# A change to a kernel

A Trainium2 kernel in raw Bass. Each change is traced through the code before it is run; then its result is given, and at the end why.

## The inputs

From the reference program:

~~~python
D_MODEL = 1024
BATCH = 1
SEQ = 512
DEPTH = 1
CHUNK = 64
N_META = 16
N_PAD = CHUNK - N_META
EPS = 1e-6
SSD_EXPAND = 2
SSD_D_INNER = SSD_EXPAND * D_MODEL
SSD_HEAD_DIM = 64
SSD_N_HEADS = SSD_D_INNER // SSD_HEAD_DIM
SSD_N_GROUPS = 8
SSD_HEADS_PER_GROUP = SSD_N_HEADS // SSD_N_GROUPS
SSD_D_STATE = 128
SSD_CONV_W = 4
SSD_CONV_DIM = SSD_D_INNER + 2 * SSD_N_GROUPS * SSD_D_STATE
SC_WIDTH = D_MODEL
SC_CONV_W = 3
N_BRANCH = 2
PEER_HEADS = 8
PEER_N_KEYS = 128
PEER_N_EXPERTS = PEER_N_KEYS * PEER_N_KEYS
PEER_D_KEY = 256
PEER_HALF = PEER_D_KEY // 2
PEER_TOPK = 16
PEER_BLOCK = CHUNK
PROJ_SIZES = (
    SSD_D_INNER,
    SSD_D_INNER,
    SSD_N_GROUPS * SSD_D_STATE,
    SSD_N_GROUPS * SSD_D_STATE,
    SSD_N_HEADS,
    SC_WIDTH,
    SC_WIDTH,
    SC_WIDTH,
    N_BRANCH * D_MODEL,
)
PROJ_TOTAL = sum(PROJ_SIZES)
N_HEADS_A = 8
N_KV_A = 2
HEAD_DIM_A = 64
WINDOW = 128
BLOCK = 128
N_HEADS_B = 8
QK_NOPE = 64
QK_ROPE = 32
V_DIM_B = 64
Q_LORA = 256
def setup_inputs(seed=0):
    out = dict(first_inputs(seed))
    for name, value in second_inputs(seed + 1).items():
        if name != "x":
            out[name + "_2"] = value
    return out
def setup_inputs(seed=0):
    import zlib
    import numpy as np
    out = dict(_drawn_inputs(seed))
    spreads = {}
    factors = {'ssd_conv_b': 3.0,
     'ssd_d': 3.41,
     'q_a_norm_2': 8.0,
     'kv_a_norm_2': 5.047,
     'post_norm_mix_2': 10.119,
     'pre_norm_mlp_2': 36.752,
     'post_norm_mlp_2': 52.94,
     'sinks_2': 7.207}
    for name, (base, spread) in spreads.items():
        noise = np.random.default_rng([zlib.crc32(name.encode()), seed]).standard_normal(out[name].shape)
        drawn = base * np.exp(spread * noise) if base else spread * noise
        out[name] = __import__('jax').numpy.asarray(drawn.astype(out[name].dtype))
    for name, factor in factors.items():
        out[name] = (out[name] * factor).astype(out[name].dtype)
    return out
~~~

## The kernel

This version passes the check below. Parts that the changes do not touch are left out, as marked.

~~~python
from collections import namedtuple
from contextlib import ExitStack
from itertools import accumulate
import concourse.bass as bass
import numpy as np
from concourse import mybir
F32 = mybir.dt.float32
BF16 = mybir.dt.bfloat16
I32 = mybir.dt.int32
U32 = mybir.dt.uint32
ALU = mybir.AluOpType
ACT = mybir.ActivationFunctionType
AX = mybir.AxisListType.X
ds = bass.ds
P = 128
D = 1024
KD = D // P
S = 512
NT = S // P
TT = 2
TOK = TT * P
# ... lines 22 to 33 left out
HEADS, HDIM, GROUPS, STATE = 32, 64, 8, 128
HPG = HEADS // GROUPS
GW = HPG * HDIM
CONV_TAPS, SC_TAPS = 4, 3
# ... lines 38 to 47 left out
PH, NKEY, TOPK = 8, 128, 16
SLOTS = PH * TOPK
# ... lines 50 to 57 left out
Small = namedtuple("Small", "mix_gain mix2_gain mlp_gain ssd_gain sc_taps head_rows latent_gain sink pos freq count far")
# ... lines 59 to 67 left out
    def link(self, ins):
        self.mark(ins)
        self.wait()
# ... lines 71 to 74 left out
def _program(nc, t, out, top):
# ... lines 76 to 102 left out
    def sbuf(ctx, name, shape, dt=F32):
        return ctx.enter_context(nc.sbuf_tensor(unique(name), shape, dt))
    def psum(ctx, name, shape, dt=F32):
        return ctx.enter_context(nc.psum_tensor(unique(name), shape, dt))
    small = Small(
# ... lines 108 to 112 left out
        count=sbuf(top, "count16", [P, TOPK]), far=sbuf(top, "far", [P, 2, P]))
    small_in, mix_gain_in = sem("small_in", keep=True), sem("mix_gain_in", keep=True)
    ident = sbuf(top, "ident", [P, P])
    identb = sbuf(top, "identb", [P, P], BF16)
    upper = sbuf(top, "upper", [P, P])
    ones = sbuf(top, "ones", [P, P])
    hidden = sbuf(top, "hidden", [P, P], BF16)
    eps = sbuf(top, "eps", [P, 1])
    const_init, const_ready = sem("const_init"), sem("const_ready")
    with nc.Block() as block:
        @block.gpsimd
        def _(pool):
            pool.memset(ident[:], 0.0).then_inc(const_init, 1)
            pool.memset(identb[:], 0.0).then_inc(const_init, 1)
            pool.memset(upper[:], 1.0).then_inc(const_init, 1)
            pool.memset(hidden[:], 0.0).then_inc(const_init, 1)
            pool.memset(ones[:], 1.0).then_inc(const_init, 1)
            pool.memset(eps[:], EPS).then_inc(const_init, 1)
            pool.memset(small.far[:], 0.0).then_inc(const_init, 1)
# ... lines 132 to 134 left out
            for m in (ident, identb):
# ... lines 136 to 139 left out
            pool.affine_select(out=hidden[:], in_=hidden[:], compare_op=ALU.is_ge, fill=NEG, base=0,
                               pattern=[[1, P]], channel_multiplier=-1).then_inc(const_ready, 1)
            pool.affine_select(out=small.far[:, 0, :], in_=small.far[:, 0, :], compare_op=ALU.is_gt, fill=FAR, base=0,
                               pattern=[[1, P]], channel_multiplier=-1).then_inc(const_ready, 1)
            pool.affine_select(out=small.far[:, 1, :], in_=small.far[:, 1, :], compare_op=ALU.is_ge, fill=FAR, base=0,
# ... lines 145 to 150 left out
    def norm_turn(tag, src, gain, dst, off, load=None, meta=None, row_gain_dram=None, keep=None, turn=True,
                  bg=None, ahead=(), constants=(), ready=None, room=None):
        n_tiles = src.shape[1]
        with ExitStack() as ctx:
# ... lines 155 to 164 left out
            scale = sbuf(ctx, tag + "scale", [P, n_tiles + 1])
# ... lines 166 to 176 left out
            parts = [(src[:, i, :], normed[:, i, :], i, P) for i in range(n_tiles)]
# ... lines 178 to 180 left out
            def _(sp):
# ... lines 182 to 184 left out
                if load is not None:
                    for i in range(n_tiles):
                        sp.dma_start(src[:, i, :], load[i * P:(i + 1) * P, :]).then_inc(loaded[i], 16)
# ... lines 188 to 307 left out
    bg = Experts(nc, t, sem, experts, block, ident)
    chosen_ready = sem("chosen_ready", keep=True)
    first = ExitStack()
    with first:
# ... lines 312 to 331 left out
        def block_one(half, buffers, lend, bg, plans):
# ... lines 333 to 337 left out
            with ExitStack() as ctx:
# ... lines 339 to 341 left out
                with ExitStack() as mixed:
# ... lines 343 to 359 left out
                    scan(frame, (ident, identb, upper, ones, hidden, eps),
# ... lines 361 to 401 left out
    def mix_two(first, T, seen, now, plan, per, prepared=None):
# ... lines 403 to 405 left out
        with ExitStack() as ctx:
# ... lines 407 to 448 left out
            attend(frame, (ident, identb, hidden), small, qaT, qbT, seen, outA, outB, first, T, now, per,
# ... lines 450 to 461 left out
    def mlp_two(first, T, now, plan, output=None, coming=None, adding=None):
# ... lines 463 to 507 left out
    nc, t, sem, sbuf, psum, block, enter, leave, leave_sync = frame
# ... lines 509 to 519 left out
        bank = [psum(ctx, f"product{i}", [P, 512]) for i in range(4)]
# ... lines 521 to 679 left out
def scan(frame, consts, z, xs, xs_meta, bt, bt_meta, bf, cf, dt, state, rows, half, bg, gating=None):
    nc, t, sem, sbuf, psum, block, enter, leave, leave_sync = frame
    ident, identb, upper, ones, hidden, eps = consts
    M = 0 if half else META
    C = TT + (M > 0)
    N = GROUPS * TT
# ... lines 686 to 691 left out
    with ExitStack() as ctx:
# ... lines 693 to 707 left out
        ssq = sbuf(ctx, "y_ssq", [P, N])
        root = sbuf(ctx, "y_root", [P, N])
        scale = sbuf(ctx, "y_scale", [P, N])
# ... lines 711 to 750 left out
        def _(act):
# ... lines 752 to 760 left out
            for src, dst in ((totals[:, :, 0, :], from_start), (totals[:, :, 1, :], whole)):
                for x, y_ in each(src, dst):
# ... lines 763 to 773 left out
            for q in range(N + 2):
                if bg:
                    bg.diagonals(act, SETS_S + SETS_Q * q)
                if q < N:
# ... lines 778 to 790 left out
            act.wait_ge(squared, N)
# ... lines 792 to 798 left out
        def _(dve):
# ... lines 800 to 869 left out
            for q in range(N + 1):
                if q < N:
# ... lines 872 to 886 left out
                if q % QUAD == 1 and q // QUAD + 1 < N // QUAD:
# ... lines 888 to 899 left out
        def _(pe):
# ... lines 901 to 908 left out
            def begin(q):
# ... lines 910 to 917 left out
                pe.matmul(seg[q % 2][:], identb[:], hidden[:].unsqueeze(1).to_broadcast([P, HPG, P]),
# ... lines 919 to 941 left out
            for q in range(N + 1):
                if q + 1 < N and not bg:
                    begin(q + 1)
                if q < N and gating:
# ... lines 946 to 952 left out
                if q < N:
# ... lines 954 to 968 left out
                if q + 1 < N and bg:
# ... lines 970 to 974 left out
class Experts:
# ... lines 976 to 980 left out
    def __init__(self, nc, t, sem, ctx, block, ident):
# ... lines 982 to 994 left out
        self.halves = []
# ... lines 996 to 1006 left out
    def start(self, half, u, h, chosen, weight, ready):
        self.halves.append((u, h, weight))
# ... lines 1009 to 1025 left out
    def plan(self, n):
        self.base, self.goal = self.goal, min(self.goal + n, UNITS * len(self.halves))
# ... lines 1028 to 1052 left out
    def activate(self, act, n=UNITS):
        while self.active < TT * len(self.halves):
# ... lines 1055 to 1061 left out
    def use(self, dve, n):
        for n in range(self.done, min(self.done + n, self.goal)):
            half, dot, m, at = self.place(n)
            u, h, weight = self.halves[half]
# ... lines 1066 to 1093 left out
        ins = dve.tensor_tensor(h, h, u, ALU.add)
# ... lines 1095 to 1105 left out
def merge(frame, ident, uT, z, yT, gates, vT, h, small, half, bg):
    nc, t, sem, sbuf, psum, block, enter, leave, leave_sync = frame
# ... lines 1108 to 1111 left out
    before_c, own = slice(C0 - SC_TAPS + 1, C0 + TOK), slice(C0, C0 + TOK)
    with ExitStack() as ctx:
# ... lines 1114 to 1145 left out
        def _(sp):
            enter(sp)
            for n, src in enumerate(sources):
# ... lines 1149 to 1154 left out
                sp.dma_start(dst, src).then_inc(landed[n % 2], 16)
            leave_sync(sp)
        @block.tensor
        def _(pe):
# ... lines 1159 to 1166 left out
            for i in range(0, 2 if own_gates else 0):
                for s in range(2):
                    pe.wait_ge(landed[s], i * 16 + 16)
                    for q in range(2):
                        pe.wait_ge(gates_used, i * 4 + (2 * s + q + 1))
                        for j in range(2):
                            c = (2 * q + j) * P
                            for k in range(KD):
                                ins = pe.matmul(turned[2 * s + q][:, j, :], slab[s][:, k, c:c + P], uT[:, k, own],
# ... lines 1176 to 1189 left out
            for n in range(CONV, SSD):
                pe.wait_ge(landed[n % 2], 16 * (n // 2 + 1))
                for q in range(2):
                    conv = (n - CONV) % 3 < 2
                    tiles(r, lambda j, k: slab[n % 2][:, k, (2 * q + j) * P:(2 * q + j + 1) * P],
                          lambda k: uT[:, k, before_c if conv else own], KD, W if conv else TOK)
# ... lines 1196 to 1304 left out
def route(frame, slab_loader, ident, uT, slab, chosen, weight, room, count, bg,
          landed, chosen_ready, keys, keys_in):
    nc, t, sem, sbuf, psum, block, enter, leave, leave_sync = frame
    Q = 2 * PH
    with ExitStack() as ctx:
# ... lines 1310 to 1328 left out
        scores = [psum(ctx, f"scores{i}", [P, NT, NKEY]) for i in range(2)]
# ... lines 1330 to 1333 left out
        top_ = kept("pairs_top").rearrange("p (h n) -> p h n", h=PH)
# ... lines 1335 to 1346 left out
        def exponents(act, n):
            _, h0, h1 = CHOICES[n]
            act.wait_ge(centred, n + 1)
            act.activation(top_[:, h0:h1, :], top_[:, h0:h1, :], ACT.Exp).then_inc(exped, 1)
# ... lines 1351 to 1357 left out
        def _(pe):
# ... lines 1359 to 1367 left out
            def score_tile(i, j):
                pe.wait_ge(q_used, i * 8 + (j + 1 + 2))
                pe.wait_ge(scores_used, i * 8 + (j + 1))
                for m in range(TT):
                    ins = pe.matmul(scores[j % 2][:, m, :], qT[j % 2][:, m * P:(m + 1) * P],
# ... lines 1373 to 1394 left out
        def _(act):
# ... lines 1396 to 1401 left out
            def drain_scores(i, j):
                act.wait_ge(scores_done, i * 8 + (j + 1))
                act.wait_ge(searched, i * 8 + (j + 1))
                act.activation(score[j % 2][:], scores[j % 2][:, 0:TT, :], ACT.Copy).then_inc(scores_used, 1)
# ... lines 1406 to 1426 left out
        def _(dve):
# ... lines 1428 to 1446 left out
            for i in range(2):
                for j in range(8):
                    dve.wait_ge(scores_used, i * 8 + (j + 1 + 2))
                    own = lambda x: lambda r: x[:, r, (i * 8 + j) * TOPK:(i * 8 + j + 1) * TOPK]
                    sixteen(TT, own(best), own(at_u),
# ... lines 1452 to 1459 left out
            for n, (m, h0, h1) in enumerate(CHOICES):
# ... lines 1461 to 1471 left out
                sixteen(h1 - h0, lambda r: top_[:, h0 + r, :], lambda r: pos[:, h0 + r, :], lambda r: pairs[:, h0 + r, :],
                        lambda r: pairs_rest[:, h0 + r, :])
                top = top_[:, heads, :]
# ... lines 1475 to 1502 left out
                for side in range(2):
# ... lines 1504 to 1511 left out
                    src, width, free = found, TOPK, SLOTS * TOPK
                    while width > 2:
                        width //= 2
                        dst = marks[:, free:free + count_ * width].rearrange("p (s n) -> p s n", n=width)
                        chain.link(dve.tensor_tensor(dst, src[:, :, 0:width], src[:, :, width:], ALU.add))
                        src, free = dst, free + count_ * width
                    chain.link(dve.tensor_tensor(key_no[:, side, slots], src[:, :, 0], src[:, :, 1], ALU.add))
# ... lines 1519 to 1522 left out
                chain.link(dve.tensor_reduce(expsum[:, heads], top, AX, ALU.add))
# ... lines 1524 to 1542 left out
    nc, t, sem, sbuf, psum, block, enter, leave, leave_sync = frame
# ... lines 1544 to 1548 left out
        bank = [psum(ctx, f"in2_product{i}", [P, 512]) for i in range(4)]
        both = [b[:, 0:2 * W].rearrange("p (j n) -> p j n", j=2) for b in bank]
# ... lines 1551 to 1620 left out
def latent_heads(frame, ident, eps, small, constants_in, latent, qbT, kbT, values, first, T, bg):
    nc, t, sem, sbuf, psum, block, enter, leave, leave_sync = frame
# ... lines 1623 to 1630 left out
    with ExitStack() as ctx:
# ... lines 1632 to 1637 left out
        scale = sbuf(ctx, "latent_scale", [P, T, 2])
# ... lines 1639 to 1648 left out
        bank = [psum(ctx, f"lat_bank{i}", [P, 512]) for i in range(4)]
# ... lines 1650 to 1695 left out
        def _(dve):
# ... lines 1697 to 1711 left out
            for i, (quarter, shift) in enumerate(((0.25, np.pi / 2), (0.0, 0.0))):
# ... lines 1713 to 1716 left out
                src = angle[:]
                for c in (C1, C2, C3):
                    chain.link(dve.scalar_tensor_tensor(w, turns[:], -c, src, ALU.mult, ALU.add))
                    src = w
# ... lines 1721 to 1765 left out
        def _(pe):
# ... lines 1767 to 1792 left out
            for n in range(2 * HB):
                if n >= 4:
                    pe.wait_ge(head_used[n % 2], (n - 4) // 2 + 1)
                src = k_tm if n % 2 else q_tm
                for m in range(T):
                    ins = pe.transpose(bank[n % 4][0:QB, m * P:(m + 1) * P], src[:, m, n // 2, :], ident[:])
                ins.then_inc(head_turned, 1)
            leave(pe)
def norm_twice(frame, ident, eps, x, row_gain, room, gain, gain_in, xT, bg, ahead, ready):
    nc, t, sem, sbuf, psum, block, enter, leave, leave_sync = frame
    T = x.shape[1]
    scaled_x = room[:, 0:T * D].rearrange("p (m d) -> p m d", m=T)
    normed = room[:, T * D:2 * T * D].rearrange("p (m d) -> p m d", m=T)
    with ExitStack() as ctx:
        ss, root, scale = (sbuf(ctx, "final_" + n, [P, T, 2]) for n in ("ss", "root", "scale"))
# ... lines 1808 to 1814 left out
        def _(sp):
# ... lines 1816 to 1818 left out
            for dst, src, landed in ahead:
                sp.dma_start(dst, src).then_inc(landed, 16)
# ... lines 1821 to 1887 left out
def project_heads(frame, ident, eps, small, constants_in, xT, slab, landed, rest, rest_in, gates, qaT, kaT, latent, lora,
                  qbT, kbT, values, first, bg):
    nc, t, sem, sbuf, psum, block, enter, leave, leave_sync = frame
# ... lines 1891 to 1908 left out
    with ExitStack() as ctx:
        gain, freq, pos_i = small.latent_gain, small.freq, small.pos[:, first:first + 1]
        square = sbuf(ctx, "latent_square", [P, Q_LORA])
        ss, root, scale = (sbuf(ctx, "latent_" + n, [P, 2]) for n in ("ss", "root", "scale"))
# ... lines 1913 to 1916 left out
        bank = [psum(ctx, f"in2_product{i}", [P, 512]) for i in range(3)]
        both = [b[:, 0:2 * P].rearrange("p (j n) -> p j n", j=2) for b in bank]
# ... lines 1919 to 1940 left out
        def _(pe):
# ... lines 1942 to 1989 left out
            for n in range(2 * HB):
                if n >= 4:
                    pe.wait_ge(head_used[n % 2], (n - 4) // 2 + 1)
                src = k_tm if n % 2 else q_tm
                pe.transpose(head_bank[n % 4][0:QB, 0:P], src[:, n // 2, :], ident[:]).then_inc(head_turned, 1)
# ... lines 1995 to 2033 left out
            drain_gates(1)
            for side in range(2):
                act.wait_ge(head_done, 2 + side + 1)
                b = head_bank[2 + side][:].rearrange("p (h d) -> p h d", d=KVB)
                act.activation(k_tm[:, 4 * side:4 * side + 4, 0:NOPE], b[:, :, 0:NOPE], ACT.Copy)
                act.activation(values[:, 0, 4 * side:4 * side + 4, :], b[:, :, NOPE:], ACT.Copy).then_inc(kv_ready, 1)
            drain_gates(2)
            drain_gates(3)
            for n in range(0, 2 * HB, 2):
                act.wait_ge(head_turned, n + 1)
                act.activation(qbT[0:QB, n // 2, :], head_bank[n % 4][0:QB, 0:P], ACT.Copy).then_inc(head_used[0], 1)
            leave(act)
            if bg:
                bg.activate(act)
        @block.vector
        def _(dve):
            enter(dve)
            chain = Chain(dve, step)
            dve.wait_ge(*constants_in)
            chain.link(dve.tensor_copy(pos[:], pos_i))
            chain.link(dve.tensor_scalar(angle[:], freq[:], pos[:], None, ALU.mult))
            for i, (quarter, shift) in enumerate(((0.25, np.pi / 2), (0.0, 0.0))):
                w = wave[:, i, :]
                chain.link(dve.tensor_scalar(turns[:], angle[:], 1.0 / TURN, quarter, ALU.mult, ALU.add))
                chain.link(dve.tensor_scalar(turns[:], turns[:], ROUND, None, ALU.add))
                chain.link(dve.tensor_scalar(turns[:], turns[:], ROUND, None, ALU.subtract))
                src = angle[:]
                for c in (C1, C2, C3):
                    chain.link(dve.scalar_tensor_tensor(w, turns[:], -c, src, ALU.mult, ALU.add))
                    src = w
                chain.link(dve.tensor_scalar(w, w, float(shift), LIMIT, ALU.add, ALU.min))
                ins = dve.tensor_scalar(w, w, -LIMIT, None, ALU.max)
                if i == 0:
                    chain.link(ins)
                else:
                    ins.then_inc(reduced, 1)
            if bg:
                bg.use(dve, 6)
            dve.wait_ge(rooted, 2)
            chain.link(dve.reciprocal(scale[:], root[:]))
            dve.tensor_scalar(normed[:, 0:2, :], lora[:, 0, 0:CKV].rearrange("p (a b) -> p a b", b=P),
                              scale[:, 0:1], None, ALU.mult).then_inc(scaled, 1)
            dve.tensor_scalar(normed[:, 2, :], lora[:, 0, CKV:KR], scale[:, 1:2], None, ALU.mult).then_inc(scaled, 1)
            if bg:
                bg.use(dve, 6)
            dve.wait_ge(waved, 1)
            def rotate(x, out, heads, parts, sem=None):
                c, s = (wave[:, i, :].unsqueeze(1).to_broadcast([P, heads, H2]) for i in range(2))
                x1, x2 = x[:, :, 0:H2], x[:, :, H2:]
                for p_, a, b in zip(parts, (x1, x2, x2, x1), (c, s, c, s)):
                    chain.mark(dve.tensor_tensor(p_, a, b, ALU.mult))
                chain.wait()
                pairs = ((out[:, :, 0:H2], parts[0], parts[1], ALU.subtract), (out[:, :, H2:], parts[2], parts[3], ALU.add))
                for o, a, b, op in pairs:
                    ins = dve.tensor_tensor(o, a, b, op)
                    if sem:
                        ins.then_inc(sem, 1)
                    else:
                        chain.mark(ins)
            rotate(lora[:, 0:1, KR:], krot[:].unsqueeze(1), 1, [p_[:, 0:1, :] for p_ in part])
            chain.wait()
            dve.tensor_copy(k_tm[:, :, NOPE:], krot[:].unsqueeze(1).to_broadcast([P, HB, ROPE])).then_inc(kv_dve, 1)
            if bg:
                bg.use(dve, 6)
            for side in range(2):
                dve.wait_ge(head_done, side + 1)
                dve.tensor_copy(q_tm[:, 4 * side:4 * side + 4, :],
                                head_bank[side][:, 0:HB * QB // 2].rearrange("p (h d) -> p h d", d=QB)).then_inc(q_ready, 1)
            dve.wait_ge(q_ready, 2)
            rotate(q_tm[:, :, NOPE:], q_tm[:, :, NOPE:], HB, part, roped)
            if bg:
                bg.use(dve, 8)
            for n in range(1, 2 * HB, 2):
                dve.wait_ge(head_turned, n + 1)
                dve.tensor_copy(kbT[0:QB, n // 2, :], head_bank[n % 4][0:QB, 0:P]).then_inc(head_used[1], 1)
            leave(dve)
            if bg:
                bg.use_rest(dve)
def attend(frame, consts, small, qaT, qbT, seen, outA, outB, first, T, bg, per, ahead):
    nc, t, sem, sbuf, psum, block, enter, leave, leave_sync = frame
# ... lines 2114 to 2120 stand in the diff
        return list(range(max(m - 1, 0), m + 1)) if kind == "A" else list(range(m + 1))
    with ExitStack() as ctx:
        pos_i, sink, far = small.pos[:, first:first + T], small.sink, small.far
        pos = sbuf(ctx, "pos2", [P, T])
        row_i = sbuf(ctx, "pos_row_i", [P, S], I32)
        row = sbuf(ctx, "pos_row", [P, S])
        dist = sbuf(ctx, "dist", [P, T, 2, P])
        neg = sbuf(ctx, "neg_dist", [P, T, 2, P])
        sink8 = sbuf(ctx, "sink_scaled", [P, HA])
        e = [sbuf(ctx, f"biased{i}", [P, 2 * P + 1]) for i in range(2)]
        p_ = [sbuf(ctx, f"probs{i}", [P, S + 1]) for i in range(4)]
        pT = [sbuf(ctx, f"probsT{i}", [P, S]) for i in range(2)]
        top_ = sbuf(ctx, "att_max", [P, N])
# ... lines 2134 to 2140 stand in the diff
        s_done, stat, exp_done, p_ready, t_done, pt_ready, pv_done, out_done = (
            sem("att_" + x) for x in ("scores_done", "stat", "exp_done", "p_ready", "t_done",
                                      "pt_ready", "pv_done", "out_done"))
        @block.sync
        def _(sp):
            enter(sp)
            sp.dma_start(row_i[:], t["positions_2"].partition_broadcast(P).rearrange("p a n -> p (a n)")).then_inc(row_in, 16)
            for dst, src, landed in ahead:
                sp.dma_start(dst, src).then_inc(landed, 16)
            leave_sync(sp)
        @block.tensor
        def _(pe):
# ... lines 2153 to 2160 stand in the diff
                for part in range(len(seen)):
                    own = [k for k in ks if k // TT == part]
# ... lines 2163 to 2169 stand in the diff
                                        start=True, stop=True, skip_group_check=True)
                    else:
                        pe.matmul(o, qbT[0:QB, h, m * P:(m + 1) * P], kbT[0:QB, h, keys], start=True, stop=False,
                                  skip_group_check=True)
# ... lines 2174 to 2180 stand in the diff
                if u >= 2:
                    pe.wait_ge(pt_ready, u - 1)
                for i in range(len(blocks(u))):
                    ins = pe.transpose(t_bank[u % 2][:, i * P:(i + 1) * P], p_[u % 4][:, i * P:(i + 1) * P], ident[:])
                ins.then_inc(t_done, 1)
            def weigh(u):
                kind, m, h = units[u]
                pe.wait_ge(pt_ready, u + 1)
                if u >= 2:
                    pe.wait_ge(out_done, u - 1)
                ks = blocks(u)
                side = slice(h % 2 * 64, h % 2 * 64 + 64)
                for i, k in enumerate(ks):
                    _, latent, _, values = seen[k // TT]
                    v = latent[:, k % TT, h // 4 * DA:h // 4 * DA + DA] if kind == "A" else values[:, k % TT, h, :]
# ... lines 2196 to 2204 stand in the diff
                    weigh(u - 4)
                if bg:
                    bg.tensor_sums(pe, per * u)
            if bg:
                bg.tensor_sums(pe, UNITS)
            leave(pe)
        @block.scalar
        def _(act):
            enter(act)
            def exps(u):
                kind, m, h = units[u]
                act.wait_ge(stat, u + 1)
                if u >= 4:
                    act.wait_ge(t_done, u - 3)
                n = len(blocks(u)) * P
                if kind == "A":
# ... lines 2221 to 2227 stand in the diff
                act.wait_ge(t_done, u + 1)
                if u >= 2:
                    act.wait_ge(pv_done, u - 1)
                n = len(blocks(u)) * P
                act.activation(pT[u % 2][:, 0:n], t_bank[u % 2][:, 0:n], ACT.Copy).then_inc(pt_ready, 1)
            def norm(u):
                n = len(blocks(u)) * P
                act.wait_ge(inverted, u + 1)
                act.activation(p_[u % 4][:, 0:n], p_[u % 4][:, 0:n], ACT.Copy, scale=inv[:, u:u + 1]).then_inc(p_ready, 1)
            def out(u):
                kind, m, h = units[u]
                act.wait_ge(pv_done, u + 1)
                side = slice(h % 2 * 64, h % 2 * 64 + 64)
                o = outA if kind == "A" else outB
                act.activation(o[side, h // 2, m * P:(m + 1) * P], o_bank[u % 2][side, 0:P], ACT.Copy).then_inc(out_done, 1)
            for u in range(N + (5 if bg else 3)):
                if bg:
                    bg.activate(act, per * u)
                    bg.diagonals(act, per * u)
                if u < N:
                    exps(u)
                if bg and 0 <= u - 1 < N:
                    norm(u - 1)
                if 0 <= u - 3 < N:
                    drain(u - 3)
                if bg and 0 <= u - 5 < N:
                    out(u - 5)
            if bg:
                bg.diagonals(act, UNITS)
            leave(act)
            if bg:
                bg.activate(act)
        @block.vector
        def _(dve):
            enter(dve)
            chain = Chain(dve, step)
            def distances():
                dve.wait_ge(row_in, 16)
                chain.mark(dve.tensor_scalar(sink8[:], sink[:], 1.0 / SA, None, ALU.mult))
                chain.mark(dve.tensor_copy(pos[:], pos_i))
                chain.mark(dve.tensor_copy(row[:], row_i[:]))
                chain.wait()
                for m in range(T):
                    for k in range(2):
                        at = max(first + m - 1 + k, 0)
                        chain.mark(dve.tensor_scalar(neg[:, m, k, :], row[:, at * P:(at + 1) * P], pos[:, m:m + 1], None,
                                                     ALU.subtract))
                chain.wait()
                chain.link(dve.scalar_tensor_tensor(dist[:], neg[:], -1.0, neg[:], ALU.mult, ALU.max))
                chain.link(dve.tensor_tensor(dist[:], dist[:], far[:].unsqueeze(1).to_broadcast([P, T, 2, P]), ALU.max))
            def stats(u):
                kind, m, h = units[u]
                n = len(blocks(u)) * P
                dve.wait_ge(s_done, u + 1)
                if kind == "A":
                    if u >= 2:
                        dve.wait_ge(exp_done, u - 1)
# ... lines 2285 to 2296 stand in the diff
                n = len(blocks(u)) * P
                dve.wait_ge(exp_done, u + 1)
                if bg:
                    dve.reciprocal(inv[:, u:u + 1], total[:, u:u + 1]).then_inc(inverted, 1)
                    return
                chain.link(dve.reciprocal(inv[:, u:u + 1], total[:, u:u + 1]))
                dve.tensor_scalar(p_[u % 4][:, 0:n], p_[u % 4][:, 0:n], inv[:, u:u + 1], None,
                                  ALU.mult).then_inc(p_ready, 1)
            def out(u):
                kind, m, h = units[u]
                dve.wait_ge(pv_done, u + 1)
                side = slice(h % 2 * 64, h % 2 * 64 + 64)
                o = outA if kind == "A" else outB
                dve.tensor_copy(o[side, h // 2, m * P:(m + 1) * P], o_bank[u % 2][side, 0:P]).then_inc(out_done, 1)
            for u in range(N + 5):
                if u < N:
                    stats(u)
                if 0 <= u - 1 < N:
                    norm(u - 1)
                if not bg and 0 <= u - 5 < N:
                    out(u - 5)
                if u == DISTANCES_AT:
                    distances()
                if bg:
                    bg.use(dve, per)
            leave(dve)
            if bg:
                bg.use_rest(dve)
def merge_two(frame, slab, landed, outA, outB, gates, mixed, T, bg, ahead):
    nc, t, sem, sbuf, psum, block, enter, leave, leave_sync = frame
    KW = WA // P
    W = T * P
    with ExitStack() as ctx:
        slab = slab + [sbuf(ctx, "out2_slab2", [P, KD * SLAB])]
        bank = [psum(ctx, f"out2_product{i}", [P, 512]) for i in range(4)]
        both = [b[:, 0:2 * W].rearrange("p (j n) -> p j n", j=2) for b in bank]
        landed = landed + [sem(f"out2_landed{i}") for i in range(2, 4)]
        product, used, drained = sem("out2_product_done"), sem("gated_b"), sem("out2_drained")
        @block.sync
        def _(sp):
            enter(sp)
            for i in range(2):
                if i:
                    sp.wait_ge(product, KD // 2)
                sp.dma_start(slab[(2 + i) % 3][:].rearrange("p (k n) -> p k n", k=KD),
                             t["w_out_2"][i]).then_inc(landed[2 + i], 16)
            for dst, src, in_ in ahead:
                sp.dma_start(dst, src).then_inc(in_, 16)
            leave_sync(sp)
        @block.tensor
        def _(pe):
            enter(pe)
            n = 0
            for i, src in enumerate((outA, outB)):
                pe.wait_ge(landed[i], 16)
                w = slab[i][:].rearrange("p (k n) -> p k n", k=KW)
                for q in range(KD // 2):
                    if n >= 4:
                        pe.wait_ge(drained, n - 3)
                    for j in range(2):
                        for k in range(KW):
                            ins = pe.matmul(both[n % 4][:, j, :], w[:, k, (2 * q + j) * P:(2 * q + j + 1) * P],
                                            src[:, k, :], start=k == 0, stop=k == KW - 1)
                    ins.then_inc(product, 1)
                    n += 1
            pe.wait_ge(drained, KD)
            for i in range(2):
                pe.wait_ge(landed[2 + i], 16)
                w = slab[(2 + i) % 3][:].rearrange("p (k n) -> p k n", k=KD)
                for m in range(T):
                    pe.wait_ge(drained, n - 3)
                    for k in range(KD):
                        ins = pe.matmul(bank[n % 4][:], gates[:, k, m * P:(m + 1) * P],
                                        w[:, k, :], start=k == 0, stop=k == KD - 1)
                    ins.then_inc(product, 1)
                    n += 1
            leave(pe)
        @block.vector
        def _(dve):
            enter(dve)
            for n in range(KD):
                dve.wait_ge(product, n + 1)
                g = gates[:, 2 * n:2 * n + 2, :]
                if n < KD // 2:
                    dve.tensor_tensor(g, g, both[n % 4], ALU.mult).then_inc(drained, 1)
                else:
                    dve.tensor_tensor(g, g, both[n % 4], ALU.mult).then_inc(used, 1)
                    dve.wait_ge(used, n - KD // 2 + 1)
                    o = gates[:, 2 * n - KD:2 * n - KD + 2, :]
                    dve.tensor_tensor(o, o, g, ALU.add).then_inc(drained, 1)
                if bg:
                    bg.use(dve, 4 if T > 1 else 1)
            leave(dve)
            if bg:
                bg.use_rest(dve)
        @block.scalar
        def _(act):
# ... lines 2394 to 2402 left out
def norm_add(frame, tag, src, gain, gain_in, h, eps, bg, out=None, ready=None):
    nc, t, sem, sbuf, psum, block, enter, leave, leave_sync = frame
    T = src.shape[1]
    with ExitStack() as ctx:
        square = sbuf(ctx, tag + "square", [P, D])
        term = [sbuf(ctx, f"{tag}term{i}", [P, D]) for i in range(2)]
        ss, root, scale = (sbuf(ctx, tag + x, [P, T]) for x in ("ss", "root", "scale"))
# ... lines 2410 to 2425 left out
        def _(act):
            enter(act)
            for m in range(T):
                act.activation(square[:], src[:, m, :], ACT.Square, accum_out=ss[:, m:m + 1]).then_inc(squared, 1)
# ... lines 2430 to 2435 left out
        def _(dve):
# ... lines 2437 to 2439 left out
            for m in range(T):
# ... lines 2441 to 2444 left out
                chain.link(dve.scalar_tensor_tensor(term[m % 2][:], src[:, m, :], scale[:, m:m + 1], gain[:],
# ... lines 2446 to 2452 left out
def mlp(frame, xT, slab, landed, y, T, bg, ahead, ident, eps, coming, adding):
    nc, t, sem, sbuf, psum, block, enter, leave, leave_sync = frame
# ... lines 2455 to 2466 left out
    with ExitStack() as ctx:
        upT = sbuf(ctx, "upT", [P, 2 * PER, W])
        bank = [psum(ctx, f"mlp_up{i}", [P, 512]) for i in range(UPS)]
# ... lines 2470 to 2492 left out
        def _(sp):
# ... lines 2494 to 2506 left out
            for dst, src, in_ in ahead:
                sp.dma_start(dst, src).then_inc(in_, 16)
# ... lines 2509 to 2659 left out
~~~

## The check

Each version is built for the chip and then run in the instruction-level simulator with its race detector on. The run must end, and the outputs must be finite and agree with the reference within bounds. A version can fail by a data race, a semaphore race, a deadlock, NaN or inf, wrong values, a read of memory that it has not written, or a refusal by the build. The simulator fills memory that was never written with NaN and refuses most reads of bytes that still belong to an earlier tile. The race detector takes semaphore waits and drains, with what follows from them, as order. Queue order serves between TensorE's matmuls and transposes, except in the row-tile case below; on another engine it does not order a compute instruction's write after an earlier compute instruction's read, whatever the distance. It also counts as data races, when nothing orders them, two engines on one PSUM bank and 32-partition quadrant, reads included; two matmuls from different row tiles of one tiling mode into one bank and quadrant; and two Pool instructions in which different Q7 cores both read or both write the same 16 partitions, the cores being counted from each operand's start partition. A wait on an engine's compute instruction covers its earlier compute instructions. Most reads of SBUF or PSUM bytes last written under another tensor's name are refused, padding included.

## Change 1, to the kernel above

~~~diff
--- before.py
+++ after.py
@@ -2114,7 +2114,7 @@
     ident, identb, hidden = consts
     SA, SB = DA ** -0.5, QB ** -0.5
     units = [("B", m, h) for m in range(T) for h in range(HB)] + [("A", m, h) for m in range(T) for h in range(HA)]
-    N, DISTANCES_AT = len(units), 3
+    N, DISTANCES_AT, LEAD, SLOTS_S = len(units), 3, 2, 4
     def blocks(u):
         kind, m, _ = units[u]
         m += first
@@ -2134,7 +2134,11 @@
         nb = sbuf(ctx, "att_bias", [P, N])
         total = sbuf(ctx, "att_sum", [P, N])
         inv = sbuf(ctx, "att_inv", [P, N])
-        s_bank = [psum(ctx, f"att_scores{i}", [P, 512]) for i in range(2)]
+        if T > 1:
+            halves = [psum(ctx, f"att_scores{i}", [P, 2, 2 * P]) for i in range(2)]
+            s_bank = [halves[i % 2][:, i // 2, :] for i in range(SLOTS_S)]
+        else:
+            s_bank = [psum(ctx, f"att_scores{i}", [P, 512])[:] for i in range(SLOTS_S)]
         t_bank = [psum(ctx, f"att_turned{i}", [P, 512]) for i in range(2)]
         o_bank = [psum(ctx, f"att_out{i}", [P, 512]) for i in range(2)]
         row_in, step, inverted = sem("pos_row_in"), sem("att_step"), sem("att_inverted")
@@ -2153,8 +2157,8 @@
             enter(pe)
             def scores(u):
                 kind, m, h = units[u]
-                if u >= 2:
-                    pe.wait_ge(exp_done, u - 1)
+                if u >= SLOTS_S:
+                    pe.wait_ge(exp_done, u - SLOTS_S + 1)
                 ks = blocks(u)
                 n = len(ks) * P
                 side = slice(h % 2 * DA, h % 2 * DA + DA)
@@ -2163,7 +2167,7 @@
                     if not own:
                         continue
                     keys = slice(own[0] % TT * P, (own[-1] % TT + 1) * P)
-                    o = s_bank[u % 2][:, (own[0] - ks[0]) * P:(own[-1] - ks[0] + 1) * P]
+                    o = s_bank[u % SLOTS_S][:, (own[0] - ks[0]) * P:(own[-1] - ks[0] + 1) * P]
                     kaT, _, kbT, _ = seen[part]
                     if kind == "A":
                         ins = pe.matmul(o, qaT[side, h // 2, m * P:(m + 1) * P], kaT[side, h // (HA // KVA), keys],
@@ -2174,7 +2178,7 @@
                 if kind == "A":
                     ins.then_inc(s_done, 1)
                 else:
-                    pe.matmul(s_bank[u % 2][:, n - P:n], hidden[:], identb[:], start=False, stop=True,
+                    pe.matmul(s_bank[u % SLOTS_S][:, n - P:n], hidden[:], identb[:], start=False, stop=True,
                               skip_group_check=True).then_inc(s_done, 1)
             def turn(u):
                 pe.wait_ge(p_ready, u + 1)
@@ -2196,9 +2200,11 @@
                     ins = pe.matmul(o_bank[u % 2][side, 0:P], v, pT[u % 2][:, i * P:(i + 1) * P],
                                     start=i == 0, stop=i == len(ks) - 1)
                 ins.then_inc(pv_done, 1)
+            for u in range(LEAD):
+                scores(u)
             for u in range(N + 4):
-                if u < N:
-                    scores(u)
+                if u + LEAD < N:
+                    scores(u + LEAD)
                 if 0 <= u - 2 < N:
                     turn(u - 2)
                 if 0 <= u - 4 < N:
@@ -2221,7 +2227,7 @@
                     n += 1
                     src, scale = e[u % 2][:, 0:n], SA
                 else:
-                    src, scale = s_bank[u % 2][:, 0:n], SB
+                    src, scale = s_bank[u % SLOTS_S][:, 0:n], SB
                 act.activation(p_[u % 4][:, 0:n], src, ACT.Exp, bias=nb[:, u:u + 1], scale=scale,
                                accum_out=total[:, u:u + 1]).then_inc(exp_done, 1)
             def drain(u):
@@ -2285,12 +2291,12 @@
                     slope = 2.0 ** (-8.0 * (h + 1) / HA)
                     far = dist[:, m].rearrange("p k n -> p (k n)")[:, 2 * P - n:]
                     chain.mark(dve.tensor_copy(e[u % 2][:, n:n + 1], sink8[:, h:h + 1]))
-                    chain.link(dve.scalar_tensor_tensor(e[u % 2][:, 0:n], far, -slope / SA, s_bank[u % 2][:, 0:n],
+                    chain.link(dve.scalar_tensor_tensor(e[u % 2][:, 0:n], far, -slope / SA, s_bank[u % SLOTS_S][:, 0:n],
                                                         ALU.mult, ALU.add))
                     chain.link(dve.tensor_reduce(top_[:, u:u + 1], e[u % 2][:, 0:n + 1], AX, ALU.max))
                     dve.tensor_scalar(nb[:, u:u + 1], top_[:, u:u + 1], -SA, None, ALU.mult).then_inc(stat, 1)
                 else:
-                    chain.link(dve.tensor_reduce(top_[:, u:u + 1], s_bank[u % 2][:, 0:n], AX, ALU.max))
+                    chain.link(dve.tensor_reduce(top_[:, u:u + 1], s_bank[u % SLOTS_S][:, 0:n], AX, ALU.max))
                     dve.tensor_scalar(nb[:, u:u + 1], top_[:, u:u + 1], -SB, None, ALU.mult).then_inc(stat, 1)
             def norm(u):
                 kind, m, h = units[u]
~~~

### Trace

**Step 1. The hunks.**
- Hunk 1: adds the constants `LEAD` = 2 and `SLOTS_S` = 4.
- Hunk 2: `s_bank` goes from two PSUM tensors of 512 F32 to four slots. For `T > 1` the slots are views of two tensors `[P, 2, 2 * P]`; for `T == 1` they are four whole tensors.
- Hunk 3: in `scores(u)` the `exp_done` wait goes from `u - 1` for `u >= 2` to `u - 3` for `u >= 4`.
- Hunks 4 and 5: the score matmuls and the masking matmul write `s_bank[u % SLOTS_S]`.
- Hunk 6: TensorE issues `scores(0)` and `scores(1)` ahead, then `scores(u + LEAD)` in trip `u`.
- Hunk 7: ScalarE's exp for kind B reads slot `u % 4`.
- Hunk 8: VectorE's `stats` reads slot `u % 4`.

**Step 2. What does each slot occupy?** For `T > 1`, a `[P, 2, 256]` F32 tensor holds 2 * 256 * 4 = 2048 bytes per partition, which is exactly one PSUM bank. The mapping is `halves[i % 2][:, i // 2, :]`:
- slot 0: bank X, bytes 0..1023;
- slot 1: bank Y, bytes 0..1023;
- slot 2: bank X, bytes 1024..2047;
- slot 3: bank Y, bytes 1024..2047.

Units `u` and `u + 2` therefore have disjoint bytes in the same bank. For `T == 1` there are four separate banks of 2048 bytes.

**Step 3. Slot width.** With `first = 0` and `T = 2`, kind B has `list(range(m + 1))`, at most two blocks, so n = 256, and kind A has at most two as well. Both fit 256 columns. With `T == 1` a slot is 512 wide and four blocks fit. A call with `T = 2` and `first = 2` would need 512 columns in a 256-column slot; the calls of `mix_two` are left out, so this stays unsettled and is not used.

**Step 4. Bank count.** For `T > 1`: 2 + 2 + 2 = 6 banks, as before. For `T == 1`: 4 + 2 + 2 = 8 banks, all that a partition has. Whether `Experts` still holds PSUM tensors then depends on left-out lines, so the total cannot be formed. SBUF is unchanged.

**Step 5. Is byte reuse of a slot guarded?** `scores(4)` writes slot 0 and waits `exp_done >= 1`, which is met by `exps(0)`. That exp waited `stat >= 1`, so `stats(0)` is finished too. In the middle, `scores(12)` waits `exp_done >= 9`, so `exps(8)` is complete, the previous owner of slot 0. At the end with N = 32, `scores(31)` waits for 28, the exp of unit 27, slot 3. For kind A, `exps` reads `e[u % 2]`, which `stats` wrote after reading the slot. Every byte reuse is ordered by `pe.wait_ge(exp_done, u - SLOTS_S + 1)`.

**Step 6. Is bank sharing guarded too?** TensorE's first trips for `T > 1`:
- ahead: `scores(0)` into bank X, `s_done` = 1; `scores(1)` into bank Y, `s_done` = 2;
- trip u = 0: `if u + LEAD < N: scores(u + LEAD)` gives `scores(2)`. Since 2 < 4 there is no wait. It writes slot 2, the second half of bank X.

VectorE meanwhile runs `stats(0)`. Its wait is `dve.wait_ge(s_done, u + 1)`, that is 1, met as soon as `scores(0)` completes. It then issues `dve.tensor_reduce(top_[:, u:u + 1], s_bank[u % SLOTS_S][:, 0:n], AX, ALU.max)`, a read of bank X on all 128 partitions.

Does anything order that read with the matmuls of unit 2? A path from `stats(0)` to TensorE would go through `stat`, then `exp_done`, but TensorE has waited on neither. A path from `scores(2)` to `stats(0)` would need `s_done >= 3`, but VectorE waits only for 1. The first `turn` comes in trip 2, after `scores(4)`, so `p_ready` supplies nothing either. In trip 0 the optional `bg.tensor_sums(pe, per * u)` comes after `scores(2)`, so it cannot hold that matmul back. The two accesses are unordered on one bank and all four quadrants.

**Step 7. Does it matter with disjoint bytes?** The Trainium skill's page "PSUM — Partial Sum Buffer" states that a TensorE write and a VectorE or ScalarE access to one bank and quadrant collide even at disjoint columns, and that the guard must go by bank and quadrant. The check counts the same pairing as a data race.

**Step 8. A middle trip.** At trip 8, `scores(10)` waits `exp_done >= 7`, the exp of unit 6. Unit 8 lies in the same bank X (slot 0 against slot 2). Its `stats(8)` and the ScalarE exp reading `s_bank[0]` are not covered by a count of 7. The old wait would have demanded 9. ScalarE's `exps(u)` thus conflicts with `scores(u + 2)` as VectorE does. VectorE's `stats(u + 2)` could also read the bank while ScalarE's `exps(u)` reads it: for kind B, `stats(2)` waits only `s_done >= 3`, with no wait on `exp_done`. That is a second pairing, ScalarE read against VectorE read.

**Step 9. Accumulation bits.** `start=True` in `scores(2)` clears the written bits of all of bank X, unit 0's half included. Unit 0's group, ending with the `hidden` matmul and `stop=True`, was issued whole before it, and matmuls execute in program order. No later accumulating matmul goes to slot 0 without a fresh start. The values survive.

**Step 10. Deadlock?** `scores(u + 2)` waits for `exps(u - 2)`, which needs `stats(u - 2)` and `t_done >= u - 5`, met by `turn(u - 6)`. That turn is issued in trip u - 4, before the waiting point. For u = 10: `exps(8)` needs `t_done >= 5`, from `turn(4)` in trip 6. No cycle appears. Each unit is scored once: 0 and 1 ahead, 2..N-1 in the loop.

**Step 11. The `T == 1` path.** Four distinct banks mean that unit `u + 2` never shares one with unit `u`, and bank reuse coincides with slot reuse, closed by the wait of step 5. That path is clean of this fault. Is the `T > 1` path used at all? `TT = 2`, `seen[k // TT]`, and `bg.use(dve, 4 if T > 1 else 1)` in `merge_two` all point to a two-tile call; the call itself is left out.

**Step 12. Weighing.** The leading fault is the unordered sharing of a bank in the two-tile form, met at the very first units: TensorE's `scores(2)` against VectorE's `stats(0)`. The lack of order holds on every schedule. A build refusal over PSUM space in the one-tile form, or a slice too wide, is possible only through unseen lines. The forecast is a data race as a PSUM bank conflict.

Verdict before the run: it fails with a data race (chance of passing: 4 in 100).

### Result

The version failed with a data race.

~~~text
PsumBankConflict: PSUM bank conflict (core 0): DVE READ(att_scores0_519) and the earlier PE WRITE(att_scores0_519) both use PSUM bank 2, partitions 0-31, and nothing orders them: the earlier instruction is PE instruction #3258 and engine DVE is only synchronized with PE instructions through #3254.
Prior Instruction I-14677 :  PE Matmult out=[dt.float32@att_scores0_519_set+256:[[512, 128], [1, 128]]] in=[dt.bfloat16@identb_17_set:[[128, 128], [1, 128]], dt.bfloat16@hidden_20_set:[[128, 128], [1, 128]]] start_tensor_calc=False stop_tensor_calc=True tile_size=(128, 128) tile_position=(0, 0)  update:S[att_scores_done_528]++1
Current Instruction I-15461 : DVE TensorReduce wait:S[att_scores_done_528]>=1 out=[dt.float32@att_max_515_set:[[32, 128], [1, 1]]] in=[dt.float32@att_scores0_519_set:[[512, 128], [1, 128]]] op=AluOpType.max axis=AxisListType.X  update:S[att_step_526]++1
~~~

## Trying a fix

Step 6 found this fault. `stats(0)` is the DVE read of `att_scores0_519` waiting for count 1; PE #3258, at offset +256 and 128 wide, is `scores(2)`'s masking matmul. DVE knows PE only through #3254. Each unit within reach needs its own bank.

~~~diff
--- before.py
+++ after.py
@@ -2115,5 +2115,5 @@
     SA, SB = DA ** -0.5, QB ** -0.5
     units = [("B", m, h) for m in range(T) for h in range(HB)] + [("A", m, h) for m in range(T) for h in range(HA)]
-    N, DISTANCES_AT, LEAD, SLOTS_S = len(units), 3, 2, 4
+    N, DISTANCES_AT, LEAD, SLOTS_S = len(units), 3, 2, 3 if T > 1 else 4
     def blocks(u):
         kind, m, _ = units[u]
@@ -2135,11 +2135,7 @@
         total = sbuf(ctx, "att_sum", [P, N])
         inv = sbuf(ctx, "att_inv", [P, N])
-        if T > 1:
-            halves = [psum(ctx, f"att_scores{i}", [P, 2, 2 * P]) for i in range(2)]
-            s_bank = [halves[i % 2][:, i // 2, :] for i in range(SLOTS_S)]
-        else:
-            s_bank = [psum(ctx, f"att_scores{i}", [P, 512])[:] for i in range(SLOTS_S)]
+        s_bank = [psum(ctx, f"att_scores{i}", [P, 512])[:] for i in range(SLOTS_S)]
         t_bank = [psum(ctx, f"att_turned{i}", [P, 512]) for i in range(2)]
-        o_bank = [psum(ctx, f"att_out{i}", [P, 512]) for i in range(2)]
+        o_bank = [psum(ctx, "att_out", [P, 512])] * 2
         row_in, step, inverted = sem("pos_row_in"), sem("att_step"), sem("att_inverted")
         s_done, stat, exp_done, p_ready, t_done, pt_ready, pv_done, out_done = (
~~~

Three whole score banks separate `scores(u + 2)` from units u and u + 1; its wait covers `exps(u - 1)`, which `turn(u - 2)` already needs. Output parity equals head parity, so one `att_out` bank holds partitions 0-63 and 64-127, different quadrants, and the two-tile total stays 6. Width 512 also settles step 3. The remaining risks are a build check on the shared output bank and waits in the left-out `Experts` code. Chance of passing: 88 in 100.

The patched version passed the check.

The pass confirms that the patched version cures the fault and that the shared output bank is accepted; it was not run on a chip. In the two-tile form it gives up the fourth score slot. Without `bg`, "which `turn(u - 2)` already needs" fails for `turn(0)` and `turn(1)`: VectorE's `norm(u - 2)` sets `p_ready` without waiting for `exps(u - 1)`, and only the later turns have the `pt_ready` wait, which covers it. The one-tile form's output merge, down to 7 banks, is not proven needed. Whether the two-tile form needs it to stay at 6 depends on the PSUM held by left-out lines. No other printed place needs mending.

## Why change 1 failed

Disjoint columns of one PSUM bank and quadrant still collide between two engines; the rule comes from the Trainium skill's page "PSUM — Partial Sum Buffer" and from the check. Before the change, two whole banks and the wait for `u - 1` made sharing a bank the same as sharing a guarded slot. A chip would be harmed where the accesses overlap in time: the page reports an error status and wrong data for colliding readers (not run).

The trace in hindsight. The forecast was right, and step 6 decided it. Step 8 is false in part: "`stats(2)` waits only `s_done >= 3`, with no wait on `exp_done`". Before `stats(2)`, VectorE's trip 1 runs `norm(0)`, whose `dve.wait_ge(exp_done, u + 1)` demands 1, so `exps(0)` has finished and that read pair is ordered. The same step's pairing of ScalarE's exp with `scores(u + 2)` stands, and the patched version lacks it, having whole banks. Steps 3, 4 and 11 left call sites open: `att_max` with row 32 shows N = 32, so the two-tile form does run. The one-tile form takes 7 banks in the patched version, and in the failing version its 8 led to no refusal by the build.

To carry over. When a change packs several slots into one PSUM bank, check that each access is ordered against every other engine's accesses, reads included, to all slots in that bank and quadrant, also in the lead-in trips that skip the wait.
